# A change to a kernel

A Trainium2 kernel in Tile. Each change is traced through the code before it is run; then its result is given, and at the end why.

## The inputs

From the reference program:

~~~python
D_MODEL = 1024
BATCH = 1
SEQ = 1024
DEPTH = 2
N_MIXERS = 2
N_ATTN_LAYERS = (DEPTH + 1) // 2
N_POOL_LAYERS = DEPTH // 2
GRID_W = 64
EPS = 1e-6
HEAD_DIM = 64
N_HEADS = D_MODEL // HEAD_DIM
N_KV_HEADS = 4
GQA_GROUP = N_HEADS // N_KV_HEADS
Q_BLOCK = 128
ROPE_THETA = 10000.0
ROPE_PAIRS = HEAD_DIM // 4
QKV_DIM = (N_HEADS + 2 * N_KV_HEADS) * HEAD_DIM
POOL_WINDOWS = (2, 4, 8, 16)
N_POOL_GROUPS = len(POOL_WINDOWS)
POOL_GROUP_W = D_MODEL // N_POOL_GROUPS
MEM_LEN = 256
X_HEADS = 4
X_HEAD_DIM = D_MODEL // X_HEADS
D_FF = 2816
CONV_W = 3
kernel_name = "hybrid_axial_gqa_pool_encoder"
_drawn_inputs = setup_inputs
def setup_inputs(seed: int = 0) -> dict:
    key = jax.random.key(seed)
    ks = jax.random.split(key, 24)
    f32 = jnp.float32
    def nrm(k, shape, scale):
        return jax.random.normal(k, shape, f32) * scale
    def gain(k, shape):
        return 1.0 + 0.05 * jax.random.normal(k, shape, f32)
    na, nb = N_ATTN_LAYERS, N_POOL_LAYERS
    return {
        "x": nrm(ks[0], (BATCH, SEQ, D_MODEL), 1.0),
        "mem": nrm(ks[1], (BATCH, MEM_LEN, D_MODEL), 1.0),
        "attn_norm": gain(ks[2], (na, D_MODEL)),
        "attn_w_qkv": nrm(ks[3], (na, D_MODEL, QKV_DIM), D_MODEL ** -0.5),
        "attn_q_gain": gain(ks[4], (na, HEAD_DIM)),
        "attn_k_gain": gain(ks[5], (na, HEAD_DIM)),
        "attn_w_o": nrm(ks[6], (na, N_HEADS * HEAD_DIM, D_MODEL), (N_HEADS * HEAD_DIM) ** -0.5),
        "pool_norm": gain(ks[7], (nb, D_MODEL)),
        "pool_w": nrm(ks[8], (nb, N_POOL_GROUPS, POOL_GROUP_W, POOL_GROUP_W), POOL_GROUP_W ** -0.5),
        "pool_scale": gain(ks[9], (nb, D_MODEL)),
        "xattn_norm": gain(ks[10], (DEPTH, D_MODEL)),
        "mem_norm": gain(ks[11], (DEPTH, D_MODEL)),
        "xattn_w_q": nrm(ks[12], (DEPTH, D_MODEL, D_MODEL), D_MODEL ** -0.5),
        "xattn_w_kv": nrm(ks[13], (DEPTH, D_MODEL, 2 * D_MODEL), D_MODEL ** -0.5),
        "xattn_w_o": nrm(ks[14], (DEPTH, D_MODEL, D_MODEL), D_MODEL ** -0.5),
        "ffn_norm": gain(ks[15], (DEPTH, D_MODEL)),
        "ffn_w_up": nrm(ks[16], (DEPTH, D_MODEL, 2 * D_FF), D_MODEL ** -0.5),
        "ffn_conv_w": nrm(ks[17], (DEPTH, CONV_W, 2 * D_FF), CONV_W ** -0.5),
        "ffn_conv_b": nrm(ks[18], (DEPTH, 2 * D_FF), 0.02),
        "ffn_w_down": nrm(ks[19], (DEPTH, D_FF, D_MODEL), D_FF ** -0.5),
        "final_norm": gain(ks[20], (D_MODEL,)),
    }
def setup_inputs(seed=0):
    import zlib
    import numpy as np
    out = dict(_drawn_inputs(seed))
    spreads = {}
    factors = {'attn_norm': 8.0,
     'attn_q_gain': 8.0,
     'attn_k_gain': 8.0,
     'xattn_norm': 7.677,
     'mem_norm': 5.33,
     'ffn_conv_b': 9.59,
     'pool_norm': 3.791,
     'pool_scale': 3.934,
     'ffn_norm': 3.691}
    for name, (base, spread) in spreads.items():
        noise = np.random.default_rng([zlib.crc32(name.encode()), seed]).standard_normal(out[name].shape)
        drawn = base * np.exp(spread * noise) if base else spread * noise
        out[name] = __import__('jax').numpy.asarray(drawn.astype(out[name].dtype))
    for name, factor in factors.items():
        out[name] = (out[name] * factor).astype(out[name].dtype)
    return out
~~~

## The kernel

This version passes the check below. Parts that the changes do not touch are left out, as marked.

~~~python
from contextlib import ExitStack
from functools import partial
import numpy as np
import concourse.bass as bass
import concourse.tile as tile
from concourse import mybir
from concourse.masks import make_identity
F32 = mybir.dt.float32
F32R = mybir.dt.float32r
AF = mybir.ActivationFunctionType
OP = mybir.AluOpType
AX = mybir.AxisListType
P = 128
D = 1024
S = 1024
NT = S // P
# ... lines 17 to 30 left out
PAD = 8
PIECE = P - 2 * PAD
# ... lines 33 to 134 left out
class Plan:
# ... lines 136 to 146 left out
    def add(self, kind, n, emit, reads=(), writes=(), take=(), uses=(), gives=None, late=None, room=None):
        if room and ("room", room[0]) in self.last:
            reads = [*reads, ("room", room[0])]
        elif room:
# ... lines 151 to 154 left out
        op = {"engine": engine, "busy": busy, "lag": lag, "emit": emit, "take": take, "gives": gives, "end": None,
# ... lines 156 to 187 left out
    def run(self):
# ... lines 189 to 201 left out
        def begin(op):
            if any(o["end"] is None for o in op["after"]):
                return None
            t = max([self.free[op["engine"]], op["begin"]] + [o["end"] for o in op["after"]])
# ... lines 206 to 219 left out
        while any(left.values()):
# ... lines 221 to 237 left out
            self.free[e], op["end"] = t + op["busy"], t + op["lag"]
            self.slots.now, self.slots.until = t, op["end"]
            op["emit"]()
            takers = [o for o in takers if o is not op]
            for k in op["keys"]:
                uses[k] -= 1
                if not uses[k] and k in pools:
                    self.slots.until = max(o["end"] for o in self.users[k])
                    self.ended.get(k, lambda: None)()
                    self.room[pools[k]].append(self.slots.until)
            if op["gives"]:
                pool, n = op["gives"]
                self.room[pool] += [op["end"]] * n
        self.slots.timed(False)
        self.over = {e: max(0.0, t - self.free["PE"]) for e, t in self.free.items()}
class Seven:
    LO, HI = slice(0, 512), slice(512, 1024)
# ... lines 255 to 259 left out
    def save(self, n, t):
        c = slice(n * 512, (n + 1) * 512)
# ... lines 262 to 418 left out
    def plan_sub(self, plan, out, p, q, reads, writes, uses=(), late=None):
# ... lines 420 to 433 left out
    def plan_rest(self, plan):
        if self.began:
            plan.known.update({(f"X{NT - 1}", h): 5.4 for h in range(2)})
        self.plan_turned(plan, NT - 1)
        self.plan_late(plan, *((5, 7), (3, 5, 7), (5, 7)) if self.began else [(1, 3, 5, 7)] * 3)
    def plan_load(self, plan, f, *js, new={}):
# ... lines 440 to 443 left out
        for j in js:
# ... lines 445 to 459 left out
    def plan_product(self, plan, f, n, last):
# ... lines 461 to 466 left out
        plan.add("product", 12, emit, [op] + [("H", right, t) for t in range(right not in ("B11", "B21"), NT, 2)], [(bank, f)],
# ... lines 468 to 476 left out
    def plan_first(self, plan, n, places):
        if self.began:
            for f, js in ((0, (0, 1, 2)), (1, (0,))):
                for j in js:
# ... lines 481 to 496 left out
        self.plan_load(plan, 0, 0, 1, new={0: (0, 2), 1: (1,)})
        self.plan_left(plan, 0, *self.EVERY, late=14.0)
    @staticmethod
    def order(n):
        order = [(2, 0), (1, 0), None, (2, 1), (1, 1), (5, 0), (5, 1), (3, 0), (3, 1), (6, 0), (6, 1), (7, 0), (7, 1),
                 (4, 0), (2, 2), (4, 1)]
        for f in range(2, n):
            order += [(1, f), (5, f), (6, f), (3, f), (7, f)] + ([(2, f + 1)] if f + 1 < n else []) + [(4, f)]
        return order
# ... lines 506 to 517 left out
class Kernel:
# ... lines 519 to 622 left out
    def attention(self):
# ... lines 624 to 628 left out
        units = [(j, hh, i) for j in range(NT // 2) for hh in range(NH) for i in range(2)]
# ... lines 630 to 654 left out
        with tc.tile_pool(name="qk", bufs=1, reuse_waits="tile") as qk, self.psum("psq", 1, 6) as self.ps:
            sets = [[qk.tile([P, 2048], F32R, name=f"T{i}") for i in range(2)], [R.get(), R.get()], [R.get(), R.get()]]
            hT = [[R.get() for _ in range(4)] for _ in range(2)]
            tab = qk.tile([P, NT, 2, HD], F32, name="tab")
# ... lines 659 to 661 left out
            def plan_tables():
# ... lines 663 to 670 left out
                def cos(z, ts):
                    if z == "K" and "K" not in tabs:
                        tabs["K"] = self.scr().rearrange("p (t i c) -> p t i c", t=NT, i=2)
                    nc.gpsimd.tensor_tensor(out=tabs[z][:, ts, 0], in0=tab[:, ts, 0],
                                            in1=g[z][:, None, :].to_broadcast([P, NT // 2, HD]), op=OP.mult)
                def sin(z, ts, x):
                    d6, t6 = (y[:, ts, 1].rearrange("p t (x i c) -> p t x i c", x=2, i=2) for y in (tabs[z], tab))
                    g4 = g[z].rearrange("p (x i c) -> p x i c", x=2, i=2)
                    for i in range(2):
                        nc.gpsimd.tensor_tensor(out=d6[:, :, x, i], in0=t6[:, :, x, i],
                                                in1=g4[:, None, x, 1 - i].to_broadcast([P, NT // 2, ROPE_PAIRS]), op=OP.mult)
                plan.add("load", 1.1, load, (), ["tab", "gK"], late=-3.0)
                plan.add("scale", 0.5, scaled, ["gK"], ["gK"])
                for z, h in both:
                    key, new, ts = ("tab", z, h), [("scr", "tabK")] if (z, h) == ("K", 0) else (), slice(4 * h, 4 * h + 4)
# ... lines 686 to 729 left out
            def plan_weights(piece, c0, s, sizes=(4, 4), late=()):
# ... lines 731 to 734 left out
                for j, n in enumerate(sizes):
                    k0 = sum(sizes[:j])
                    raw, k, ks = ("wraw", piece, s, k0, len(plan.ops)), ("w", s, k0), slice(k0, k0 + n)
# ... lines 738 to 748 left out
            def plan_gemm(it, piece, t, ended=lambda: None, gives=None):
                s, b = where[piece], ("out", it)
                wh, wl = (self.R_(z).rearrange("p (a b) -> p a b", a=8) for z in sets[s])
                def emit():
                    p = at[b] = self.psB()[:, :256]
                    for k in range(NK):
                        self.mm3(p, *self.blk(hT[t // 4], k, slice(t % 4 * P, (t % 4 + 1) * P)), wh[:, k], wl[:, k],
# ... lines 756 to 760 left out
            def plan_begin(its):
                s = where[its[0][0]]
                wh, wl = (self.R_(z).rearrange("p (a b) -> p a b", a=8) for z in sets[s])
                def emit(it, t, n):
# ... lines 765 to 767 left out
                    for k in range(2 * n, 2 * n + 2):
                        self.mm3(at[b], *self.blk(hT[0], k, slice(t * P, t * P + P)), wh[:, k], wl[:, k], k == 0, k == NK - 1, True)
# ... lines 770 to 878 left out
            def plan_scores(u):
# ... lines 880 to 895 left out
                plan.add("product", 4, emit, [("KT", t, i) for t in range(NT) for i in range(2)] +
# ... lines 897 to 901 left out
            def main():
                at["gain"] = self.cst.tile([P, NK], F32, name="gain")
                at["rows"] = [self.cst.tile([P, NT], F32, name=f"rows{j}") for j in range(3)]
# ... lines 905 to 918 left out
                for it in QKV:
# ... lines 920 to 923 left out
                    if kind == "V":
                        if t == 4:
                            plan_weights("late", (NH + NKV) * HD, 1)
                        done = t == NT - 1
# ... lines 928 to 931 left out
                    elif kind == "K":
                        after = plan_k(t, first[t + t // 2 * 2] if t < 4 else plan_gemm(it, "K", t))
                    else:
# ... lines 935 to 940 left out
                        elif (half, g, t) == (0, NKV - 1, 3):
# ... lines 942 to 946 left out
                    if kind == "K" and t + 4 < NT:
# ... lines 948 to 964 left out
        with tc.tile_pool(name="at", bufs=1, reuse_waits="tile") as at:
# ... lines 966 to 969 left out
            def turn_p(u):
                ph, pl = parts(u)
                c = slice(u % 2 * P, (u % 2 + 1) * P)
                self.transposed(prs.pop(u), lambda g, p: self.hi_lo(ph[:, 4 * g:4 * g + 4, c], pl[:, 4 * g:4 * g + 4, c], p))
            def values(u):
# ... lines 975 to 982 left out
                for kt in range(NT):
                    v = R.tiles[V[kt // 4]].rearrange("p (k h c) -> p k h c", k=4, h=4)[:, kt % 4, kv, :]
                    nc.tensor.matmul(o, v, ph[:, kt], start=kt == 0, stop=False)
                    nc.tensor.matmul(o, v, pl[:, kt], start=False, stop=kt == NT - 1)
# ... lines 987 to 991 left out
                mine, other = (slice(HD * odd, HD * odd + HD), slice(HD - HD * odd, P - HD * odd))
# ... lines 993 to 1007 left out
    def quarter(self, hs, k, cols=slice(0, 256)):
        return (self.R.hv(h).rearrange("p (k n) -> p k n", k=4)[:, k % 4, cols] for h in hs[k // 4 * 2:k // 4 * 2 + 2])
    def cross(self, i, X, gain, steps=None, mixer=None, over={}):
# ... lines 1011 to 1064 left out
        def plan_weights(plan, key, src, late=None):
# ... lines 1066 to 1085 left out
        def plan_part(plan, c, m):
            b, cols = ("kv", c, m), slice(m * P, (m + 1) * P)
# ... lines 1088 to 1143 left out
        def plan_turn(plan, t):
# ... lines 1145 to 1149 left out
            def part(g, j):
# ... lines 1151 to 1155 left out
                for ks in [slice(0, 4)] if same else [slice(0, 2), slice(2, 4)]:
                    hi, lo = (R.blocks(z, ks, slice(t // 2 * P, (t // 2 + 1) * P)) for z in pairs)
# ... lines 1158 to 1163 left out
        def plan_values(plan, par, m, last):
            b, key = ("o", par, m), ("O", par, m)
            def emit():
                p = sm[b] = self.psB()
                for k in range(2):
                    self.mm3(p, *(R.hv(h)[:, m * P:(m + 1) * P] for h in v[2 * k:2 * k + 2]),
                             *(R.blocks(z, m % 4 // 2 * 2 + k, slice(0, 512)) for z in PT[par][m // 4 * 2:m // 4 * 2 + 2]),
# ... lines 1171 to 1177 left out
            plan.add("product", 6, emit, [("PT", t, m // 4) for t in range(par, NT, 2)] + [("v", k, m // 2) for k in range(2)], [b],
# ... lines 1179 to 1181 left out
        def main():
# ... lines 1183 to 1223 left out
            for t in range(NT):
# ... lines 1225 to 1233 left out
        return (lambda t, k: block(O[t % 2, k // 2], k, slice(t // 2 * P, (t // 2 + 1) * P))), (
            lambda t: t >= NT - 2 and R.put_half(*(h for m in range(4) for h in O[t % 2, m]))), (
            lambda n, k: block(wo["o", n, k // 2], k, slice(0, 512))), (
# ... lines 1237 to 1250 left out
        def planned(plan, late, tiles=None):
# ... lines 1252 to 1263 left out
    def rows_by(self, lhs, X, free, rhs, free_w):
# ... lines 1265 to 1272 left out
        def freed(n, t):
            if t == NT - 1:
# ... lines 1275 to 1297 left out
    def ffn_main(self, i, U, X, Xd, extra, out, begin):
# ... lines 1299 to 1338 left out
        def plan_gated(plan, f, late):
# ... lines 1340 to 1345 left out
            elif f % 2 == 0:
# ... lines 1347 to 1370 left out
        def plan_G(plan, r, qs, g, n, js):
            raw, parts, c = ("graw", r, g, n, js), [("g", r, g, n, js, k) for k in range(len(js))], len(js) * P
            at, w = PLACE.index(n) * 512 + g * 256 + js[0] * P, len(qs) * len(js) * P
            def fetch():
                GA[raw] = self.scr()
                nc.sync.dma_start(out=GA[raw][:, :w].rearrange("p (q c) -> p q c", c=c),
                                  in_=G7[qs[0]:qs[-1] + 1, :, at:at + c].rearrange("q p c -> p q c"))
            def high():
                GA[r, g, n, js] = [R.get_half() for _ in js]
                self.high(two(r, g, n, js, w)[0], GA[raw][:, :w])
            def low():
                self.low(*two(r, g, n, js, w), GA.pop(raw)[:, :w])
            plan.add("load", w / 1024, fetch, [("G", q, n) for q in qs], [raw], [("scr", raw)])
            plan.add("copy", w, high, [raw], parts, [("half", k) for k in parts], [raw])
            plan.add("add", w, low, [raw, *parts], parts, uses=[raw, *parts])
            plan.ended[parts[-1]] = lambda: R.put_half(*GA.pop((r, g, n, js)))
        def two(r, g, n, js, w):
            hs = GA[r, g, n, js]
            return [R.hv(h)[:, :w] for h in hs] if len(hs) == 2 else [h[:, :w] for h in U.halves(hs[0])]
        WD, raws = {}, {}
        WAT = (("B11", "B21"), ("T1", "T2"), ("B22", "T3"), ("T4",))
        def plan_W(plan, q, late):
            def fetch(j):
                raw = raws[q, j] = self.scr()
                both, sums, p = raw.rearrange("p (n c) -> p n c", n=2), WT[q].rearrange("n p c -> p n c"), 2 * q * P
                if j == 0:
                    nc.sync.dma_start(out=both, in_=wd[p:p + 2 * P, :512].rearrange("(n p) c -> p n c", n=2))
                elif j == 2:
                    nc.sync.dma_start(out=raw[:, :512], in_=wd[p + P:p + 2 * P, 512:])
                    nc.sync.dma_start(out=raw[:, 512:], in_=WT[q][2])
                else:
                    m, n = (0, 2) if j == 1 else (3, 1)
                    nc.sync.dma_start(out=both[:, :n], in_=sums[:, m:m + n])
            def high(n, j, h):
                x = WD[q, n] = R.get_half()
                self.high(U.halves(x)[0], raws[q, j][:, h * 512:(h + 1) * 512])
            def low(n, j, h):
                self.low(*U.halves(WD[q, n]), raws[q, j][:, h * 512:(h + 1) * 512])
            for j, names in enumerate(WAT):
                raw = ("wraw", q, j)
                plan.add("load", len(names) / 2, partial(fetch, j), (), [raw], [("scr", raw)])
                for h, n in enumerate(names):
                    k = ("w", q, n)
                    plan.add("copy", 512, partial(high, n, j, h), [raw], [k], [("half", k)], [raw])
                    plan.add("add", 512, partial(low, n, j, h), [raw, k], [k], uses=[raw, k], late=late)
                    plan.ended[k] = lambda n=n: R.put_half(WD.pop((q, n)))
        banks = {}
        def plan_down(plan, r, qs, g, js, j, n, cs=(slice(0, 512),)):
            left, right, bank, _, h = U.PRODUCTS[n]
            p = 2 * g + j
            b, parts, ws = (bank, r, p), [("g", r, g, left, js, k) for k in range(len(js))], [("w", q, right) for q in qs]
            fresh, t = n in (2, 1, 5), 2 * p + (U.PRODUCTS[n][3] == "v")
            def emit(c):
                if fresh:
                    banks[b] = self.psA()[:, :512] if bank == "x" else self.psB()
                hi, lo = (x.rearrange("p (q j c) -> p q j c", j=len(js), c=P)[:, :, js.index(j)]
                          for x in two(r, g, left, js, len(qs) * len(js) * P))
                for k, q in enumerate(qs):
                    wh, wl = (w[:, c] for w in U.halves(WD[q, right]))
                    self.mm3(banks[b][:, c], hi[:, k], lo[:, k], wh, wl, fresh and k == 0, k == len(qs) - 1, not fresh)
            def read(c):
                x = X[t][:, h * 512 + c.start:h * 512 + c.stop]
                nc.vector.tensor_tensor(out=x, in0=banks[b][:, c], in1=x, op=OP.add)
            for m, c in enumerate(cs):
                k, w = ((b, m) if m else b), c.stop - c.start
                plan.add("product", 3 * len(qs) * w / 512, partial(emit, c), parts + ws, [k],
                         [("A" if bank == "x" else "B", b)] if fresh else (), parts + ws + ([] if fresh else [b]))
                plan.add("add", w, partial(read, c), [k, ("row", t, h)], [("row", t, h)], uses=[b], late=1.5)
                if out is not None and r == len(rounds) - 1 and n in (3, 7, 4):
                    plan_final(plan, t, n, m)
        def plan_phase(plan, homes):
            home = [X[t] for t in homes]
            def plan_back(ts):
                for t in ts:
                    def back(t=t):
                        X[t] = home[t]
                        nc.sync.dma_start(out=X[t], in_=Xd[t * P:(t + 1) * P, :])
                    plan.add("load", 1, back, (), [(f"X{homes[t]}", j) for j in range(2)] + [("row", t, j) for j in range(2)])
            plan_back(range(NT - 2))
            if out is not None:
                plan_gain(plan)
            for r, qs in enumerate(rounds):
                for k, q in enumerate(qs):
# ... lines 1454 to 1466 stand in the diff
        last = {}
        def plan_gain(plan):
            def fetch():
                last["gain"] = self.bcast(self.a["final_norm"])
            plan.add("load", 1, fetch, (), ["gain"], [("scr", "gain")], late=100.0)
        def scaled(t, r, c):
            x = X[t][:, c]
            nc.vector.scalar_tensor_tensor(x, x, r, last["gain"][:, c], op0=OP.mult, op1=OP.mult)
        def leave(t, c):
            nc.sync.dma_start(out=out[t * P:(t + 1) * P, c], in_=X[t][:, c])
        def plan_final(plan, t, n, m):
            row, r, lo, hi = [("row", t, h) for h in range(2)], ("fr", t), slice(0, 512), slice(512, 1024)
            def junk(k):
                h = R.get_half()
                plan.ended[k] = lambda: R.put_half(h)
                return R.hv(h)
            def square():
                last[t] = self.row_rstd(X[t], junk(("fjunk", t)))
            def part(k, c):
                if t not in last:
                    last[t] = self.stat(4, "ss4")
                x = X[t][:, c]
                nc.scalar.activation(junk(("fjunk", t, k))[:, c], x, AF.Square, scale=D ** -0.5, accum_out=last[t][:, k:k + 1])
            def gained():
                x = X[t][:, hi]
                nc.vector.tensor_tensor(out=x, in0=x, in1=last["gain"][:, hi], op=OP.mult)
            def sums():
                s = last[t]
                nc.vector.tensor_scalar(s[:, 0:1], s[:, 0:1], s[:, 1:2], EPS, op0=OP.add, op1=OP.add)
            def rest():
                s, x = last[t], X[t][:, 256:512]
                nc.vector.scalar_tensor_tensor(junk(("fjunk", t, 2))[:, 256:512], x, 1.0 / D, x, op0=OP.mult, op1=OP.mult,
                                               accum_out=s[:, 2:3])
                nc.vector.tensor_tensor(out=s[:, 2:3], in0=s[:, 2:3], in1=s[:, 0:1], op=OP.add)
            def root():
                s = last[t]
                nc.gpsimd.tensor_tensor(out=s[:, 3:4], in0=s[:, 2:3], in1=self.mh[:, :1], op=OP.pow)
            def other():
                x = X[t][:, hi]
                nc.scalar.activation(x, x, AF.Copy, scale=last[t][:, 3:4])
            def plan_part(kind, w, f, k, rows, writes):
                j = ("fjunk", t, k)
                plan.add(kind, w, f, rows, writes, [("half", j)], [j], late=2.5)
            if t < NT - 1 and n in (3, 4):
                j = ("fjunk", t)
# ... lines 1512 to 1518 stand in the diff
                plan_part("square", 256, partial(part, 1, slice(0, 256)), 1, row[:1], [(r, 1)])
                plan.add("tiny", 1, sums, [(r, 1)], [(r, 0)], late=3.0)
            elif t == NT - 1:
                plan_part("tap", 256, rest, 2, [(r, 0), *row[:1]], [(r, 2)])
                plan.add("scale", 1, root, [(r, 2)], [r], late=3.0)
                plan.add("copy", 512, other, [r, *row[1:]], row[1:], late=4.0)
                plan.add("tap", 512, lambda: scaled(t, last[t][:, 3:4], lo), [r, "gain", *row[:1]], row[:1], uses=["gain"], late=4.0)
                for c, k in ((hi, row[1:]), (lo, row[:1])):
                    plan.add("load", 0.5, partial(leave, t, c), k, late=6.0)
        hl, raw = {}, {}
        def plan_operand(plan, kind, f, late):
            o, parts = ("raw", kind, f), [("part", kind, f, j) for j in range(2)]
            def fetch():
                raw[kind, f] = self.scr()
                src = G[(f - 2 * nq) * P:(f + 1 - 2 * nq) * P, :] if kind == "g" else wd[f * P:(f + 1) * P, :]
                nc.sync.dma_start(out=raw[kind, f], in_=src)
            def high():
                hs = hl[kind, f] = [R.get_half(), R.get_half()]
                self.high(R.hv(hs[0]), raw[kind, f])
            def low():
                self.low(*(R.hv(h) for h in hl[kind, f]), raw.pop((kind, f)))
            plan.add("load", 1, fetch, [("G", f)] if kind == "g" else (), [o], [("scr", o)])
            plan.add("copy", 1024, high, [o], parts, [("half", None)] * 2, [o])
            plan.add("add", 1024, low, [o, *parts], parts, uses=[o], late=late)
        def main():
            begin()
            U.H["T4"] = [R.get(), R.get()]
            plan = Plan(R, {"DVE": 6.5, "ACT": 4.9}, {"scr": 2, "A": 2, "B": 4, "half": len(R.freed)})
            places = {1: (1, 3), 0: (5, 7, 0), 2: (1, 3, 2)}
            fixed.update({0: X[4], 1: X[6]})
            U.plan_first(plan, NF, places)
            done = set()
            phase = plan_phase(plan, places[0] + places[2] + (4, 6))
            for item in U.order(NF):
                if item == (4, NF - 1):
                    next(phase)
                n, f = U.plan_step(plan, item, NF)
                done.add(item)
                if n in (3, 6) and {(3, f), (6, f)} <= done:
                    plan_conv(plan, "g", f)
                if n == 4:
                    plan_conv(plan, "v", f)
                    plan_gated(plan, f, {0: 4.0, 1: 8.0, 2: 12.0}.get(f, 14.0))
            for n, _ in enumerate(phase):
                if n == 55 and extra:
                    extra(plan)
            for f in range(2 * nq, NF):
                for kind in "dg":
                    plan_operand(plan, kind, f, 0.0)
            plan.run()
            return plan.over
        with self.tc.manual_schedule():
            over = main()
        ps, fs = {}, range(2 * nq, NF)
        def gemm(t, n):
            p = ps[t, n] = self.psB()
            for k, f in enumerate(fs):
                gh, gl = (R.hv(h)[:, t * P:(t + 1) * P] for h in hl["g", f])
                dh, dl = (R.hv(h)[:, n * 512:(n + 1) * 512] for h in hl["d", f])
                self.mm3(p, gh, gl, dh, dl, k == 0, k == len(fs) - 1)
            if (t, n) == (NT - 1, 1):
                R.put_half(*(h for hs in hl.values() for h in hs))
        def add(t, n):
            x = X[t][:, n * 512:(n + 1) * 512]
            nc.vector.tensor_tensor(out=x, in0=ps.pop((t, n)), in1=x, op=OP.add)
        return gemm, add, over
    def pool_weights(self, plan):
        nc, R, a = self.nc, self.R, self.a
        wsrc = a["pool_w"][0].rearrange("g (k p) c -> p (g k) c", p=P)
        wp, at = [None, None], {}
        def gain():
            at["g"] = self.scr()
            nc.sync.dma_start(out=at["g"][:NK, :P], in_=a["pool_norm"][0].rearrange("(k p) -> k p", p=P))
        def turn():
            at["ps"] = self.psB()[:, :NK]
            nc.tensor.transpose(at["ps"], at["g"][:NK, :P], self.ident[:NK, :NK])
        def column():
            at["gain"] = self.st.tile([P, NK], F32, name="pgain")
            nc.vector.tensor_copy(at["gain"], at["ps"])
        def row():
# ... lines 1599 to 1623 left out
    def pool_mixer(self, gemm, add, wp, plan, U, X):
# ... lines 1625 to 1628 left out
        end = lambda j: min(j * PIECE + PIECE + PAD, S)
        rows = lambda j: end(j) - first(j)
        covers = lambda j: range(max(first(j), 0) // P, (end(j) - 1) // P + 1)
# ... lines 1632 to 1637 left out
        def plan_rows(t):
            for n in range(2):
                b, x = ("last", t, n), [(f"X{t}", n)]
                plan.add("product", 6, partial(gemm, t, n), (), [b], [("B", b)], gives=("half", 8) if (t, n) == (NT - 1, 1) else None)
# ... lines 1642 to 1645 left out
        def plan_piece(j):
            y, junk, r, m = ("piece", j), ("yjunk", j), ("yr", j), rows(j)
            def fetch():
                Y[j] = self.scr()
                n0 = first(j)
                for t in covers(j):
                    c0, c1 = max(n0, t * P), min(end(j), (t + 1) * P)
# ... lines 1653 to 1686 left out
        def plan_out(t):
            def out(n):
# ... lines 1689 to 1695 left out
                if n:
                    R.put_half(*mT.pop(t))
                    if t == NT - 1:
# ... lines 1699 to 1703 left out
            for n in range(2):
                b, x = ("out", t, n), [(f"X{t}", n)]
                plan.add("product", 6.2, partial(out, n), ins, [b], [("B", b)], gives=("half", 6 if t == NT - 1 else 2) if n else None)
# ... lines 1707 to 1721 left out
    def run(self):
# ... lines 1723 to 1726 left out
        X = [xp.tile([P, D], F32, name=f"X{t}") for t in range(NT)]
# ... lines 1728 to 1740 left out
        gemm, add, freed = self.rows_by(lhs, X, free, lambda n, k: self.blk(ws[n], k, slice(0, 512)), lambda n: R.put(*ws[n]))
# ... lines 1742 to 1763 left out
def kernel(**inputs):
# ... lines 1765 to 1768 left out
    arrays["rope"] = np.ascontiguousarray(rope_tables().reshape(NT, P, 2 * HD).transpose(1, 0, 2).reshape(P, NT * 2 * HD))
# ... lines 1770 to 1775 left out
~~~

## The check

Each version is built for the chip and then run in the instruction-level simulator with its race detector on. The run must end, and the outputs must be finite and agree with the reference within bounds. A version can fail by a data race, a semaphore race, a deadlock, NaN or inf, wrong values, a read of memory that it has not written, or a refusal by the build. The simulator fills memory that was never written with NaN and refuses most reads of bytes that still belong to an earlier tile. Tile gives a tile its slot at its first write; tiles of one tag take their slots in the order in which the code first writes them, while other ready work may be reordered; a deadlock over slots is found when the kernel is built. The race detector takes semaphore waits and drains, with what follows from them, as order. Queue order serves between TensorE's matmuls and transposes, except in the row-tile case below; on another engine it does not order a compute instruction's write after an earlier compute instruction's read, whatever the distance. It also counts as data races, when nothing orders them, two engines on one PSUM bank and 32-partition quadrant, reads included; two matmuls from different row tiles of one tiling mode into one bank and quadrant; and two Pool instructions in which different Q7 cores both read or both write the same 16 partitions, the cores being counted from each operand's start partition. A wait on an engine's compute instruction covers its earlier compute instructions. Most reads of SBUF or PSUM bytes last written under another tensor's name are refused, padding included.

## Change 1, to the kernel above

~~~diff
--- before.py
+++ after.py
@@ -1454,13 +1454,13 @@
                     plan_W(plan, q, -3.0 * (len(qs) - 1 - k) if k < len(qs) - 1 and not r else None)
                 for g in range(2):
                     end = out is not None and (r, g) == (len(rounds) - 1, 1)
-                    order = (1, 2, 6, 5, 7, 3, 4) if end else (2, 1, 5, 6, 3, 7, 4)
+                    order = (1, 2, 6, 5, 3, 7, 4) if end else (2, 1, 5, 6, 3, 7, 4)
                     for js in ((0,), (1,)) if end else ((0, 1),):
                         for n in order:
                             plan_G(plan, r, qs, g, U.PRODUCTS[n][0], js)
                         for n in order:
                             for j in js:
-                                plan_down(plan, r, qs, g, js, j, n, *[(slice(0, 256), slice(256, 512))] * (end and (j, n) == (1, 4)))
+                                plan_down(plan, r, qs, g, js, j, n, *[(slice(0, 256), slice(256, 512))] * (end and j == 1 and n in (7, 4)))
                                 yield
                                 if (r, g, n, j) == (0, 0, 2, 0):
                                     plan_back(range(NT - 2, NT))
@@ -1512,7 +1512,7 @@
                 plan.add("square", 1024, square, row, [r], [("half", j)], [j], late=3.0)
                 plan.add("tap", 1024, lambda: scaled(t, last[t], slice(0, 1024)), [r, "gain", *row], row, uses=["gain"], late=6.0)
                 plan.add("load", 1, lambda: leave(t, slice(0, 1024)), row, late=8.0)
-            elif t == NT - 1 and n == 7:
+            elif t == NT - 1 and n == 7 and m:
                 plan_part("square", 512, partial(part, 0, hi), 0, row[1:], [(r, 0)])
                 plan.add("add", 512, gained, ["gain", *row[1:]], row[1:], uses=["gain"], late=4.0)
             elif t == NT - 1 and not m:
~~~

### Trace

1. The diff.
- Hunk 1a: the `end` order becomes `(1, 2, 6, 5, 3, 7, 4)`; product 3 now precedes 7. This changes the order of `plan_G`, `plan_down`, `plan_final`.
- Hunk 1b: for `end` and `j == 1`, product 7 as well as 4 gets `cs = (slice(0, 256), slice(256, 512))`. Touches `banks[b]`, plan keys `b` and `(b, 1)`, `X[t]` columns.
- Hunk 2: the branch `t == NT - 1 and n == 7` gains `and m`. Touches `last[7]`, keys `(r, 0)`, `(r, 1)`, `("fjunk", 7, k)`, `"gain"`.

2. Indices at the end. `end` has g = 1, so `p = 2 * g + j` is 2 or 3, and `t = 2 * p + (v)` is 4, 5 for j = 0 and 6, 7 for j = 1. `PRODUCTS` is left out. The passing branches give the mapping: n = 7 squares `hi` with `row[1:]` at t = 7, so product 7 is "v", h = 1; n = 4 squares `slice(0, 256)` with `row[:1]`, so it is "v", h = 0; n = 3 finishes even tiles through `t < NT - 1 and n in (3, 4)`.

3. `plan_final` calls for t = 7, before: (7, m=0) took the `hi` branch; (4, 0) took `not m`; (4, 1) took the last branch.

After, run by hand:
- (7, m=0): `t < NT - 1` false; `n == 7 and m` false as m = 0; `elif t == NT - 1 and not m` is true, since it does not test n. It plans `part(1, slice(0, 256))` on `row[:1]` writing `(r, 1)`, and `sums` writing `(r, 0)`.
- (7, 1): `part(0, hi)` writing `(r, 0)`, then `gained`.
- (4, 0): `part(1, ...)` and `sums` a second time.
- (4, 1): `rest`, `root`, `other`, `scaled`, `leave`.

The first call is an unintended extra square and an extra `sums`.

4. Does the extra `sums` read written bytes? The line is `tensor_scalar(s[:, 0:1], s[:, 0:1], s[:, 1:2], EPS, ...)`, with `s = last[7]`. The tile is created in `part`: `if t not in last: last[t] = self.stat(4, "ss4")`. The only writers of column 0 are `part(0, hi)` by `accum_out=last[t][:, k:k + 1]` and `sums` itself. The extra `sums` reads `(r, 1)` and writes `(r, 0)`; `part(0, hi)` is added later and also writes `(r, 0)`. Its input `("row", 7, 1)` further waits for the second half product and its VectorE add, while the extra `part(1)` needs only `("row", 7, 0)`, which no product of this trip has to write first if product 4 alone follows there. The dependency code in `Plan.add` and the body of `stat` are left out. In the printed code no fill of `ss4` exists, and the first access to column 0 in planned order is this read. That is a read of a fresh stat tile's unwritten column.

5. What the read meets. Column 1 has just been written under the new tile; column 0 has not. If the slot earlier held another stat tile, the check refuses the read of bytes last written under another tensor's name. If never written, it holds NaN. The tag "ss4" is printed only here, so which case holds depends on the unseen pool; in a kernel this long the bytes have probably been used. Both are a read of unwritten memory.

6. The repeated key `("fjunk", 7, 1)`. It is taken twice via `[("half", j)]`, used by two operations, and `plan.ended[k]` is overwritten by the second `junk(k)`. `ended` fires once when `uses[k]` reaches zero, so the first half is never returned. One half leaks at the very end; only the later `plan_operand` takes could lack it, and their count is not printed. A build stall is possible, not certain.

7. The split of product 7. `fresh` is `n in (2, 1, 5)`, so 7 is not fresh: `mm3(..., fresh and k == 0, ...)` gives no `first_mm`, and no bank is taken twice. The Trainium skill, PSUM — Partial Sum Buffer, states that a matmul without `first_mm` adds where the bit is set, so both 256-column halves accumulate on the earlier product. The half read and the next half's matmul share a bank; it warns that this collides, and Tile's bank tracking serialises the two engines. `read(c)` addresses `512 + 0..256` and `512 + 256..512`, inside `X[7]`.

8. Swapping 3 and 7. The order 5, 6, 3, 7, 4 ending already runs for other groups; fresh products 1, 2, 5 still open their banks before 3, 7, 4. For t = 5 (j = 0), 7 still precedes 4, so `square` sees both halves.

9. Values, had the read been tolerated: `part(0)` writes column 0, the second `part(1)` and `sums` rebuild it, `gained` follows its square through `row[1:]`. The output could be right, so F is unlikely.

10. Forecast. The extra `sums` of step 4 reads `last[7][:, 0:1]` before any writer, on the planned order; it ranks above the possible half leak. Expected failure: a refused read of unwritten or stale memory.

Verdict before the run: it reads memory that it has not written, or goes out of bounds (chance of passing: 17 in 100).

### Result

The version read memory that it had not written, or went out of bounds.

~~~text
RuntimeError: Attempt to read data for sbuf tensor ss4_22368 (id: 1543) accessed memory that's potentially conflicting with
  - ss4_2311 (line 545, 
~~~

## Trying a fix

Steps 3 to 5 found this fault. The refused tensor `ss4_22368` (id 1543) is the `ss4` tile `last[7]`; its column 0 still carries bytes of `ss4_2311`, whose line 545 stands before the message is cut. A repair must keep product 7's first half out of both product 4 branches.

~~~diff
--- before.py
+++ after.py
@@ -1516,8 +1516,8 @@
                 plan_part("square", 512, partial(part, 0, hi), 0, row[1:], [(r, 0)])
                 plan.add("add", 512, gained, ["gain", *row[1:]], row[1:], uses=["gain"], late=4.0)
-            elif t == NT - 1 and not m:
+            elif t == NT - 1 and n == 4 and not m:
                 plan_part("square", 256, partial(part, 1, slice(0, 256)), 1, row[:1], [(r, 1)])
                 plan.add("tiny", 1, sums, [(r, 1)], [(r, 0)], late=3.0)
-            elif t == NT - 1:
+            elif t == NT - 1 and n == 4:
                 plan_part("tap", 256, rest, 2, [(r, 0), *row[:1]], [(r, 2)])
                 plan.add("scale", 1, root, [(r, 2)], [r], late=3.0)
~~~

For `t` 7, product 7's first half now plans nothing; its second plans `part(0)` and `gained`, and product 4 plans each remaining step once. `sums` again follows a writer of column 0, and the repeated `fjunk` key disappears. The remaining risk is the split of 7: its second half writes `(b, 1)` and likely relies on TensorE keeping plan order, as product 4 already did. The swapped loads may also strain the half pool. Both seem small. Chance of passing: 88 in 100.

The patched version passed the check.

The run confirms that the patched version passes the simulator's check; it was not run on a chip. It cures the fault: with `n == 4` in both branches, product 7's first half plans nothing in `plan_final`, and `sums` again follows `part(0, hi)`. No order is added, and both the split and the new product order stay. The forecast's remark on TensorE's plan order rests on left-out lines of `Plan`; neither hunk was tested alone.

## Why change 1 failed

The rule is the check's: most reads of bytes last written under another tensor's name are refused, and a new tile does not make its columns written.

Before the change, the branch that does not test n was safe because `plan_final` was called for tile 7 with (7, m = 0) first, and the `hi` branch took that call and planned the writer of column 0. Product 4 then reached the later branches with that writer already planned.

On a chip the stale sum lands in column 0, which `part(0, hi)` writes again; whether `accum_out` replaces that value is not shown by the printed lines, so harm is unclear (not run).

The trace in hindsight. Steps 3 and 4 decided it. One clause of step 6 does not hold: the later `plan_part` takes of tile 7, for `("fjunk", 7, 0)`, the second `("fjunk", 7, 1)` and `("fjunk", 7, 2)`, could lack the half, since they are planned after the extra take. The message settles step 5's doubt: the slot held an earlier stat tile, not never-written memory. Step 6's repeated `("fjunk", 7, 1)` did not stall the build, and the patched version lacks it, since the extra take is no longer planned. The patched version keeps the split and the new order, which supports steps 7 and 8 in the simulator only. Step 2 inferred the left-out `PRODUCTS`; step 4 rested on the left-out `Plan.add` and `stat`; step 9's tolerated values were not run.

To carry over. When a condition is added to one branch of an `elif` chain, or a split creates new argument pairs such as (n, m), list every pair and the branch it now reaches. For each pair that falls into a later branch, check that every column that branch reads has already been written under the same tile.
